# A change to a kernel

A Trainium2 kernel in Tile. Each change is traced through the code before it is run; then its result is given, and at the end why.

## The inputs

From the reference program:

~~~python
D_MODEL = 1024
BATCH = 1
SEQ = 2048
DEPTH = 1
PLE_DIM = 256
MIX_WIDTH = D_MODEL
GDN_WIDTH = MIX_WIDTH // 2
HGRN_WIDTH = MIX_WIDTH - GDN_WIDTH
HEAD_DIM = 128
GDN_HEADS = GDN_WIDTH // HEAD_DIM
HGRN_HEADS = HGRN_WIDTH // HEAD_DIM
CONV_WIDTH = 4
GDN_CHUNK = 64
HGRN_CHUNK = 16
D_FF = 4 * D_MODEL
EPS = 1e-6
OFF_GDN_QKV = 0
OFF_GDN_Z = OFF_GDN_QKV + 3 * GDN_WIDTH
OFF_GDN_A = OFF_GDN_Z + GDN_WIDTH
OFF_GDN_B = OFF_GDN_A + GDN_HEADS
OFF_HG_F = OFF_GDN_B + GDN_HEADS
OFF_HG_I = OFF_HG_F + HGRN_WIDTH
OFF_HG_Q = OFF_HG_I + HGRN_WIDTH
OFF_HG_G = OFF_HG_Q + HGRN_WIDTH
IN_COLS = OFF_HG_G + HGRN_WIDTH
kernel_name = 'hymba_gdn_hgrn2_sandwich_ple'
_drawn_inputs = setup_inputs
def setup_inputs(seed: int = 0) -> dict:
    key = jax.random.key(seed)
    ks = jax.random.split(key, 20)
    f32 = jnp.float32
    nrm = lambda k, shape, scale: scale * jax.random.normal(k, shape, f32)
    gain = lambda k, shape: 1.0 + 0.02 * jax.random.normal(k, shape, f32)
    return {
        'x': jax.random.normal(ks[0], (BATCH, SEQ, D_MODEL), f32),
        'p': jax.random.normal(ks[1], (DEPTH, BATCH, SEQ, PLE_DIM), f32),
        'pre_mix_norm': gain(ks[2], (DEPTH, D_MODEL)),
        'w_in': nrm(ks[3], (DEPTH, D_MODEL, IN_COLS), D_MODEL ** -0.5),
        'gdn_conv': nrm(ks[4], (DEPTH, CONV_WIDTH, 3 * GDN_WIDTH), CONV_WIDTH ** -0.5),
        'gdn_a_log': jnp.log(jax.random.uniform(ks[5], (DEPTH, GDN_HEADS), f32, 1.0, 16.0)),
        'gdn_dt_bias': nrm(ks[6], (DEPTH, GDN_HEADS), 0.1),
        'gdn_norm': gain(ks[7], (DEPTH, HEAD_DIM)),
        'hgrn_lb_logits': nrm(ks[8], (DEPTH, HGRN_WIDTH), 1.0),
        'hgrn_norm': gain(ks[9], (DEPTH, HEAD_DIM)),
        'w_out': nrm(ks[10], (DEPTH, MIX_WIDTH, D_MODEL), MIX_WIDTH ** -0.5),
        'post_mix_norm': gain(ks[11], (DEPTH, D_MODEL)),
        'pre_mlp_norm': gain(ks[12], (DEPTH, D_MODEL)),
        'w_mlp_up': nrm(ks[13], (DEPTH, D_MODEL, D_FF), D_MODEL ** -0.5),
        'w_mlp_down': nrm(ks[14], (DEPTH, D_FF, D_MODEL), D_FF ** -0.5),
        'post_mlp_norm': gain(ks[15], (DEPTH, D_MODEL)),
        'w_ple_proj': nrm(ks[16], (DEPTH, PLE_DIM, D_MODEL), PLE_DIM ** -0.5),
        'ple_norm': gain(ks[17], (DEPTH, D_MODEL)),
        'w_ple_gate': nrm(ks[18], (DEPTH, D_MODEL, D_MODEL), D_MODEL ** -0.5),
    }
def setup_inputs(seed=0):
    import zlib
    import numpy as np
    out = dict(_drawn_inputs(seed))
    spreads = {}
    factors = {'gdn_a_log': 4.188,
     'gdn_dt_bias': 8.0,
     'gdn_norm': 21.2,
     'hgrn_norm': 15.867,
     'post_mix_norm': 10.544,
     'pre_mlp_norm': 14.339,
     'post_mlp_norm': 18.501,
     'ple_norm': 36.394}
    for name, (base, spread) in spreads.items():
        noise = np.random.default_rng([zlib.crc32(name.encode()), seed]).standard_normal(out[name].shape)
        drawn = base * np.exp(spread * noise) if base else spread * noise
        out[name] = __import__('jax').numpy.asarray(drawn.astype(out[name].dtype))
    for name, factor in factors.items():
        out[name] = (out[name] * factor).astype(out[name].dtype)
    return out
~~~

## The kernel

This version passes the check below. Parts that the changes do not touch are left out, as marked.

~~~python
from contextlib import ExitStack
from functools import partial
import numpy as np
import concourse.bass as bass
import concourse.tile as tile
from concourse import mybir
from concourse._compat import with_exitstack
F32 = mybir.dt.float32
F32R = mybir.dt.float32r
BF16 = mybir.dt.bfloat16
U32 = mybir.dt.uint32
AF = mybir.ActivationFunctionType
ALU = mybir.AluOpType
AX = mybir.AxisListType
PSUM = bass.MemoryType.PSUM
DRAM = bass.MemoryType.DRAM
P = 128
T = 2048
D = 1024
KD = D // P
QT = 512
NQ = T // QT
NC = QT // P
# ... lines 24 to 33 left out
N_ROWS = R_CONV + 48
C_IDENT, C_NEG, C_UNIT, C_MASK = 0, 1, 3, 4
N_CONST = C_MASK + len(LEVELS)
OUT_STEPS = (1, 5) + tuple(range(7, 15)) + (15, 25)
MLP_STEPS = (1, 5) + tuple(range(7, 25, 2))
A_STEPS = ((3, 6, 7, 8, 9, 10, 12, 14) + tuple(range(16, 24)) + (24, 26, 28, 30, 32, 34, 36)
           + tuple(o for c in range(38, 50, 3) for o in (c, c + 1.5, c + 2))
# ... lines 41 to 47 stand in the diff
LAST = 44
def constants():
    j = np.arange(P)[:, None]
    i = np.arange(P)[None, :]
    c = np.zeros((P, N_CONST, P), np.float32)
    c[:, C_IDENT] = (i == j)
    c[:, C_NEG] = np.where(j <= i, 0.0, -1e30)
    c[:, C_NEG + 1] = np.where((NB - 1 - j // SB) * SB + j % SB <= i, 0.0, -1e30)
# ... lines 56 to 64 left out
def trunk(ctx, tc, x, xT, pT, vecs, w_in, w_ab, gdn_a_log, gdn_dt_bias, w_out, w_up, w_down,
          w_ple, w_gate, consts, out):
    nc = tc.nc
    V, S, G, PE = nc.vector, nc.scalar, nc.gpsimd, nc.tensor
    c0 = ctx.enter_context(tc.tile_pool(name="c0", bufs=1))
    ra = ctx.enter_context(tc.tile_pool(name="ra", bufs=10))
    wctx = ctx.enter_context(ExitStack())
    wp = wctx.enter_context(tc.tile_pool(name="wp", bufs=3, side="right"))
    st = ctx.enter_context(tc.tile_pool(name="st", bufs=2))
    cp = ctx.enter_context(tc.tile_pool(name="cp", bufs=1))
    ones = cp.tile([P, P], F32R, name="ones")
    sm = ctx.enter_context(tc.tile_pool(name="sm", bufs=3))
    sm.tile([P, 16], F32, tag="pad", name="pad", bufs=1)
    dr = ctx.enter_context(tc.tile_pool(name="dr", bufs=1, space=DRAM))
    pm = ctx.enter_context(tc.tile_pool(name="pm", bufs=2, space=PSUM))
    pp = ctx.enter_context(tc.tile_pool(name="pp", bufs=4, space=PSUM))
    ph = pp
    po = ctx.enter_context(tc.tile_pool(name="po", bufs=2, space=PSUM))
    def bank(name, pool=None):
        return (pool or pm).tile([P, QT], F32, tag="ps", name=name)
    def blk(c):
        return slice(c * P, (c + 1) * P)
    mixers = ctx.enter_context(ExitStack())
    cm = mixers.enter_context(tc.tile_pool(name="cm", bufs=1))
    cst = cm.tile([P, N_CONST, P], F32, name="cst")
    rows = cp.tile([N_ROWS, P], F32, name="rows")
    dec = c0.tile([4, 2], F32, name="dec")
    ident = cst[:, C_IDENT, :]
    negm = cst[:, C_NEG : C_NEG + 2, :]
    unit = cst[:, C_UNIT, :].rearrange("p (g i) -> p g i", i=SB)
    mask = [cst[:, C_MASK + n, : P if n else P // 2] for n in range(len(LEVELS))]
# ... lines 96 to 106 left out
    def vectors():
        ps = bank("ps_rows")
        PE.transpose(ps[:, :N_ROWS], rows, ident[:N_ROWS, :N_ROWS])
        V.tensor_copy(cols, ps[:, :N_ROWS])
        V.tensor_scalar(ple_w, cols[:, R_PLE : R_PLE + KD], 0.5, None, ALU.mult)
        V.tensor_tensor(lb, lg, lg, ALU.subtract)
        S.activation(lb, lb, AF.Exp)
        V.reciprocal(lb1, lb)
        V.tensor_tensor(lb, lb, lb1, ALU.mult)
        V.tensor_tensor(lb, lb, lb, ALU.subtract)
        V.tensor_scalar(ha, lb, -0.5, 0.5, ALU.mult, ALU.add)
        V.tensor_scalar(hna, ha, -1.0, None, ALU.mult)
        V.tensor_tensor(hb, lb, ha, ALU.add)
        S.activation(nexpa, dec[:, 0:1], AF.Exp)
        V.tensor_scalar(nexpa, nexpa, -1.0, None, ALU.mult)
    mhalf = c0.tile([P, NC], F32, name="mhalf")
    V.memset(mhalf, -0.5)
    one = cm.tile([P, P], F32, name="one")
    V.memset(one, 1.0)
    V.tensor_copy(ones, one)
    def rsqrt(v):
        G.tensor_tensor(v, v, mhalf, ALU.pow)
    def split(t, eng, raw):
        S.activation(t[:, 0], raw, AF.Copy)
# ... lines 131 to 133 left out
        raw = wp.tile([P, k, P], F32, tag="raw", name=f"raw_{name}", bufs=2)
# ... lines 135 to 146 left out
    def gemm(ps, terms):
        n = len(terms)
        for i, (a, b) in enumerate(terms):
            PE.matmul(ps, a, b, start=i == 0, stop=i == n - 1)
    def project(ps, w, xt):
        terms = []
        for k, xk in enumerate(xt):
            terms += [(w[:, 0, k, :], xk[:, 0, :]), (w[:, 0, k, :], xk[:, 1, :]), (w[:, 1, k, :], xk[:, 0, :])]
        gemm(ps, terms)
    def operand(pool, src, name, scale=None, rsb=None, raw=None, stage=None):
        if raw is None:
            raw = stage.tile([P, QT], F32, tag="ld", name=f"raw_{name}", bufs=2)
            nc.sync.dma_start(raw, src)
        if scale is not None:
            V.scalar_tensor_tensor(raw, raw, scale, rsb, ALU.mult, ALU.mult)
        t = pool.tile([P, 2, QT], F32R, tag="ring", name=name)
# ... lines 163 to 166 left out
    def split_in_place(t):
        S.activation(t[:, 0], plain(t), AF.Copy)
# ... lines 169 to 178 left out
    def spread(m, name):
        rd = dr.tile([1, QT], F32, name=f"rd_{name}")
        nc.sync.dma_start(rd.rearrange("o (p n) -> (o p) n", n=NC), m)
        return rd
    def spread_load(rd, name, pool=None, tag="rsb", bufs=2):
        rsb = (pool or st).tile([P, QT], F32, tag=tag, name=f"rsb_{name}", bufs=bufs)
        nc.sync.dma_start(rsb, rd.broadcast_to([P, QT]))
        return rsb
    def row_norm(acc, scale, eps, name):
        out = []
        for _ in norm_steps(acc, scale, eps, name, out.append):
            pass
        return out[0]
    def tok(q):
        return slice(q * QT, (q + 1) * QT)
# ... lines 194 to 198 left out
    def norm_steps(acc, scale, eps, name, done, pool=None):
# ... lines 200 to 202 left out
        ps = bank(f"nrm_{name}", pool or pp)
        PE.matmul(ps, ones, hl[:, 0, :], start=True, stop=False)
        PE.matmul(ps, ones, hl[:, 1, :], start=False, stop=True)
        row = acc[0:1, :]
        S.activation(row, ps[0:1, :], AF.Copy)
# ... lines 208 to 213 left out
        V.tensor_scalar(m, m, scale, eps, ALU.mult, ALU.add)
# ... lines 215 to 219 left out
    def stage_ple(i, name):
        raw = wp.tile([P, KD, P], F32, tag="raw", name=f"raw_{name}", bufs=2)
        nc.sync.dma_start(raw.rearrange("p (d k) n -> p d k n", k=2),
                          w_ple[4 * i : 4 * i + 4].rearrange("d p k n -> p d k n"))
        def ready(eng):
            w = wp.tile([P, 2, KD, P], F32R, tag="whl", name=f"w_{name}")
            for half in range(2):
                sl = slice(half * KD // 2, (half + 1) * KD // 2)
                split(w[:, :, sl], eng, raw[:, sl])
            return w
        return ready
    def embed(q, d, w, pt, pool=None):
        ps = bank(f"mme_{q}_{d}", pool)
        project(ps, w[:, :, 2 * (d % 4) : 2 * (d % 4) + 2], pt)
        return ps
    def evacuate(q, d, ps, accs, pool, bufs, sq=None):
        e = pool.tile([P, QT], F32, tag="ld", name=f"e{q}_{d}", bufs=bufs)
        S.activation(e, ps, AF.Copy)
        accs[q] = squares(accs[q], ps, d, f"e{q}", scratch=sq)
        return lambda: nc.sync.dma_start(ed[q][d], e)
    def embed_tile(q, d, w, pt, accs, pool, bufs):
        return evacuate(q, d, embed(q, d, w, pt), accs, pool, bufs)
    ctx.enter_context(tc.manual_schedule(engines={mybir.EngineType.PE}))
    x_r, xts, accs = {}, {0: []}, {0: None, 1: None}
# ... lines 244 to 248 left out
    def mix_operands(q):
        xin[q] = []
        for k in range(KD):
            t = next_pool().tile([P, 2, QT], F32R, tag="ring", name=f"mixT{q}_{k}")
            nc.sync.dma_start(plain(t), mixd[q][k])
            split_in_place(t)
            xin[q].append(t)
# ... lines 256 to 260 left out
            raw = wp.tile([P, KD, P], F32, tag="raw", name=f"raw_out{j}", bufs=2)
            nc.sync.dma_start(raw, w_out[order[j][1]])
            staged_out[j] = raw
    def ready_out(j):
# ... lines 265 to 271 left out
        raw = staged_out.pop(j)
        if q < RAW:
            split(w, V, raw)
        else:
            nc.sync.dma_start(w[:, 1].bitcast(F32), rests[d])
            S.activation(w[:, 0], raw, AF.Copy)
# ... lines 278 to 282 left out
    clock, agenda = [0], {}
    def tick():
        for gen in agenda.pop(clock[0], ()):
            next(gen, None)
        clock[0] += 1
    def half():
        for gen in agenda.pop(clock[0] - 0.5, ()):
            next(gen, None)
    def stage(name, src, k=KD):
        raw = wp.tile([P, k, P], F32, tag="raw", name=f"raw_{name}", bufs=2)
        nc.sync.dma_start(raw, src)
        def ready():
            w = wp.tile([P, 2, k, P], F32R, tag="whl", name=f"w_{name}")
            split(w, V, raw)
            return w
        return ready
    staged, split_w = {}, {}
    with ExitStack() as ectx:
        es = ectx.enter_context(tc.tile_pool(name="es", bufs=1))
        ET = mybir.EngineType
        with tc.manual_schedule(engines={ET.SP, ET.Activation, ET.DVE}):
# ... lines 304 to 330 stand in the diff
            def make(i):
                q, d = todo[i]
# ... lines 333 to 339 stand in the diff
            def scale(k):
                V.scalar_tensor_tensor(xraw[:, k], xraw[:, k], col(R_PREMIX + k), rsb, ALU.mult, ALU.mult)
            def ready_x0(k):
                t = ra.tile([P, 2, QT], F32R, tag="ring", name=f"xt0_{k}")
# ... lines 344 to 402 stand in the diff
        mp = mctx.enter_context(tc.tile_pool(name="mp", bufs=1))
        m2 = mctx.enter_context(tc.tile_pool(name="m2", bufs=2))
        def flat(t):
            return t.rearrange("p a b -> p (a b)")
        def mt(name, tag, bufs=1, shape=(P, NC, P)):
            return mp.tile(list(shape), F32, tag=tag, name=name, bufs=bufs)
        hist = mp.tile([P, 12, 3], F32, name="hist")
# ... lines 410 to 421 left out
        def x_scale(q):
            ss2 = sm.tile([P, 2, NC], F32, tag="ss2", name=f"ss2_x{q}")
            rows4 = x[tok(q), :].rearrange("(p c) d -> p c d", c=NC)
            halves, loaded = [(c, a) for c in range(NC) for a in range(2)], []
            for i in range(len(halves) + 1):
                if i < len(halves):
                    c, a = halves[i]
                    t = m2.tile([P, QT], F32, tag="ld", name=f"xs{q}_{c}_{a}", bufs=2)
                    nc.sync.dma_start(t, rows4[:, c, a * QT : (a + 1) * QT])
                    loaded.append(t)
                if i:
                    c, a = halves[i - 1]
                    t = loaded.pop(0)
                    S.activation(t, t, AF.Square, accum_out=ss2[:, a, c : c + 1])
                yield
            ss = c0.tile([P, NC], F32, tag="ss", name=f"ss_x{q}", bufs=2)
            V.tensor_tensor(ss, ss2[:, 0, :], ss2[:, 1, :], ALU.add)
            V.tensor_scalar(ss, ss, 1.0 / D, EPS, ALU.mult, ALU.add)
            rsqrt(ss)
            yield
            x_r[q] = spread(ss, f"x{q}")
        def decays(ps, q):
            gb = mt(f"gb_{q}", "gb", 1, (36, QT))
            sp = m2.tile([4, QT], F32, tag="tmp", name=f"sp_{q}")
            se = m2.tile([4, QT], F32, tag="th", name=f"se_{q}")
            S.activation(sp, ps[0:4, :], AF.Identity, bias=dec[:, 1:2])
            V.memset(gb, 0.0)
            S.activation(gb[32:36, :], ps[32:36, :], AF.Tanh, scale=0.5)
            V.tensor_scalar(gb[32:36, :], gb[32:36, :], 0.5, 0.5, ALU.mult, ALU.add)
            V.scalar_tensor_tensor(se, sp, -1.0, sp, ALU.mult, ALU.max)
            S.activation(se, se, AF.Exp, scale=-1.0)
# ... lines 453 to 460 stand in the diff
            nc.sync.dma_start(gd, gb[0:4, :])
            yield
            back = mt(f"gbb_{q}", "gbb", 1, (36, QT // 2))
            V.tensor_copy(back.rearrange("p (n b i) -> p n b i", b=NB, i=SB), odd_back(gb))
            ps = bank(f"ps_gb_{q}", ph)
            for c in range(NC):
                PE.transpose(ps[:, c * 36 : (c + 1) * 36], back[:, blk(c // 2)] if c % 2 else gb[:, blk(c)],
                             ident[:36, :36])
            gcol = sm.tile([P, NC, 36], F32, tag="gcol", name=f"gcol_{q}", bufs=2)
            V.tensor_copy(gcol.rearrange("p c n -> p (c n)"), ps[:, : NC * 36])
            V.tensor_scalar(gcol[:, :, 4:8], gcol[:, :, 0:4], -1.0, None, ALU.mult)
            decay[q][1] = gcol
# ... lines 473 to 479 left out
        def conv_silu(ps, j, name, tag, bufs, back):
            acc = m2.tile([P, QT], F32, tag="tmp", name=f"acc_{name}")
            S.activation(acc, ps, AF.Copy, scale=col(R_CONV + 36 + j))
            S.activation(hist[:, j, :], ps[:, QT - 3 :], AF.Copy)
# ... lines 484 to 494 left out
            call(clock[0] + 1, last)
# ... lines 496 to 504 left out
        def turned(src, name, pool=None):
            ps = bank(f"t_{name}", pool)
            for c in range(NC):
                PE.transpose(ps[:, blk(c)], src[:, blk(c)], ident)
# ... lines 509 to 513 left out
        def finish(q, h, pso, zt, extra, eps, n):
            og = st.tile([P, QT], F32, tag="late", name=f"og_{n}")
            sq = st.tile([P, QT], F32, tag="acc", name=f"osq_{n}", bufs=3)
            S.activation(sq, pso, AF.Square, scale=P ** -0.5)
# ... lines 518 to 521 left out
            yield from norm_steps(sq, 1.0, eps, n, rd.append)
            yield
            rsb = spread_load(rd[0], n)
            yield
            V.scalar_tensor_tensor(og, og, col(R_GNORM if h < 4 else R_HNORM), rsb, ALU.mult, ALU.mult)
# ... lines 527 to 529 left out
        def rows_of(g):
            return slice(g * SB, (g + 1) * SB)
        def gdn_mixer(q, h, live):
            n = f"g{q}_{h}"
            gf = mt(f"gf_{n}", "gf")
            nc.sync.dma_start(flat(gf), decay[q][0][h : h + 1, :].broadcast_to([P, QT]))
            yield
# ... lines 537 to 542 stand in the diff
            S.activation(cd, glast, AF.Exp)
            V.tensor_tensor(tail, glast, gc, ALU.subtract)
            S.activation(tail, tail, AF.Exp)
            e = mt(f"e_{n}", "e")
            V.tensor_tensor(by_pair(e), by_pair(gf), negm[:, None].broadcast_to([P, NC // 2, 2, P]), ALU.add)
# ... lines 548 to 553 stand in the diff
            rk = sm.tile([P, NC], F32, tag="rk", name=f"rk_{n}")
            cc = sm.tile([P, NC], F32, tag="cc", name=f"cc_{n}")
            ncc = sm.tile([P, NC], F32, tag="ncc", name=f"ncc_{n}")
            inv = sm.tile([P, NC], F32, tag="inv", name=f"inv_{n}")
            psk = turned(kT, f"k{n}", pp)
            ktail = mt(f"kt_{n}", "ktail", 2)
            for c in range(NC):
                junk = m2.tile([P, P], BF16, tag="jk", name=f"jk_{n}_{c}")
                S.activation(junk, psk[:, blk(c)], AF.Square, accum_out=ssk[:, c : c + 1])
            for c in range(NC):
                S.activation(ktail[:, c, :], psk[:, blk(c)], AF.Copy, scale=tail[:, c : c + 1])
# ... lines 565 to 569 left out
            V.tensor_tensor(cc, rk, rk, ALU.mult)
            V.tensor_tensor(cc, cc, beta, ALU.mult)
            V.tensor_scalar(ncc, cc, -1.0, None, ALU.mult)
            V.tensor_tensor(inv, ssk, rk, ALU.mult)
            yield
            qT = live.pop("q")
            q2 = m2.tile([P, QT], F32, tag="q2", name=f"q2_{n}")
            S.activation(q2, qT, AF.Square, scale=(EPS * P) ** 0.5)
            u = mt(f"u_{n}", "u")
            qk = mt(f"qk_{n}", "qk", 2)
            for c in range(0, NC, 2):
                ps = bank(f"kk_{n}_{c}", pp).rearrange("p (a b i) -> p a b i", a=2, b=2)
                for a in range(2):
                    sl = blk(c + a)
                    PE.matmul(ps[:, a, 0, :], kT[:, sl], kT[:, sl], start=True, stop=True)
                    PE.matmul(ps[:, a, 1, :], kT[:, sl], qT[:, sl], start=True, stop=True)
# ... lines 586 to 591 left out
            V.tensor_tensor(even(kT), even(kT), even(flat(gf)), ALU.mult)
            V.tensor_tensor(odd(kT), odd(kT), odd_back(flat(gf)), ALU.mult)
            V.tensor_tensor(qT, qT, flat(gf), ALU.mult)
            kg, qg = kT, qT
            yield
            psv = turned(live.pop("v"), f"v{n}", pp)
            vt = mt(f"vt_{n}", "vt", 2)
            S.activation(flat(vt), psv, AF.Copy)
# ... lines 600 to 605 left out
            for g in range(NB):
                S.activation(um[5][rows_of(g), :, rows_of(g ^ 1)], up[rows_of(g), :, g % 2, rows_of(g ^ 1)], AF.Copy)
            for a in range(2):
                S.activation(um[6][halves[a], :, halves[1 - a]], up[halves[a], :, a, halves[1 - a]], AF.Copy)
            sys = mt(f"sys_{n}", "sys", 1, (P, SB, SB))
            nc.sync.dma_start(
                flat(sys), ud.rearrange("c b j i -> (c b) (j i)")[:, None, :].broadcast_to([NC * NB, GR, SB * SB]))
# ... lines 613 to 628 left out
                    yield
            xd = dr.tile([NC, NB, SB, SB], F32, name=f"xd_{n}")
            nc.sync.dma_start(xd.rearrange("c b (g j) i -> (c b g) (j i)", g=GR), flat(xs))
            yield
            xt = mt(f"xt_{n}", "xt", 1, (P, NC, P // 2))
            xn = mt(f"xn_{n}", "xn", 1, (P, NC, P // 2))
            G.memset(xt, 0.0)
# ... lines 636 to 642 stand in the diff
                    PE.matmul(out[:, p], lhsT[:, p], rhs[:, p], start=True, stop=True)
            def two(t):
                return t.rearrange("p (n two) i -> p n (two i)", two=2)
            def pair_bank(name):
                return bank(f"{name}_{n}", pp)[:, : QT // 2].rearrange("p (a i) -> p a i", a=2)
            psp = pair_bank("psp5")
            pairs(psp, um[5], two(xn))
            for g in range(NB):
                S.activation(part[5][rows_of(g), :, rows_of(g ^ 1)], psp[rows_of(g), :, rows_of(0 if g % 2 else 3)],
                             AF.Copy)
            yield
            psx, pst = pair_bank("psx5"), pair_bank("pst5")
            pairs(psx, two(xt), part[5])
            pairs(pst, part[5], two(xt))
            for g, to in ((1, 0), (2, 1)):
                V.tensor_copy(by_pair(xn)[rows_of(g), :, g // 2, rows_of(to)], psx[rows_of(g), :, rows_of(3 * to)])
            for g in range(NB):
                at_b = rows_of(1 + g % 2)
                S.activation(two(xt)[rows_of(g), :, at_b], pst[rows_of(g), :, at_b], AF.Copy)
            yield
            psp = pair_bank("psp6")
            pairs(psp, um[6], two(xn))
            for a in range(2):
                S.activation(part[6][halves[1 - a], :, halves[a]], psp[halves[1 - a], :, halves[a]], AF.Copy)
            yield
            psd = pair_bank("psd6")
            pairs(psd, part[6], two(xt))
            xf = by_pair(xt_full)
            for a in range(2):
                S.activation(xt_full[halves[a], :, halves[a]], xt[halves[a]], AF.Copy)
            for a in range(2):
                S.activation(xf[halves[a], :, a, halves[1 - a]], psd[halves[a], :, halves[a]], AF.Copy)
            yield
            pso = bank(f"pso_{n}", po)
            for c in range(NC):
                s = state[h]
                psa = bank(f"psa_{n}_{c}", pp)[:, :P]
                PE.matmul(psa, kg[:, blk(c)], s, start=True, stop=True)
                r = m2.tile([P, P], F32, tag="r", name=f"r_{n}_{c}", bufs=1)
                V.scalar_tensor_tensor(r, vt[:, c, :], inv[:, c : c + 1], psa, ALU.mult, ALU.subtract)
                yield
# ... lines 684 to 690 stand in the diff
                s2 = mp.tile([P, P], F32, tag=f"S{h}", name=f"S_{n}_{c}", bufs=2)
                V.scalar_tensor_tensor(s2, s, cd[:, c : c + 1], pss, ALU.mult, ALU.add)
                PE.matmul(pso[:, blk(c)], s, qg[:, blk(c)], start=True, stop=False)
                PE.matmul(pso[:, blk(c)], w, qk[:, c, :], start=False, stop=True)
                state[h] = s2
                yield
            yield from finish(q, h, pso, live.pop("z"), q2, EPS * EPS * P, n)
# ... lines 698 to 704 left out
        def fold(dst, src, func, scale=1.0):
            for odd in range(2):
                t = src.rearrange("p (n two t) -> p n two t", two=2, t=P)[:, :, odd]
                S.activation(dst[:, odd * QT // 2 : (odd + 1) * QT // 2].rearrange("p (n t) -> p n t", t=P),
                             t[:, :, ::-1] if odd else t, func, scale=scale)
        def hgrn_mixer(q, h, live):
            n = f"h{q}_{h}"
            f, qk, v, zt = (live.pop(x) for x in ("f", "qk", "v", "z"))
            qq, k = qk[:, 0], qk[:, 1]
            att = mt(f"att_{n}", "att")
            columns_of = flat(att)
# ... lines 716 to 721 left out
            S.activation(by_half(both[:, 0], 1), side(qq, QT, 1, True), AF.Copy)
# ... lines 723 to 728 left out
            S.activation(by_half(both[:, 1], 2), side(qq, QT, 2, True), AF.Copy)
            yield
            for lev, s in enumerate(LEVELS):
# ... lines 732 to 735 left out
                if lev == 1:
                    ps0 = bank(f"at_{n}_d", ph)[:, : QT // 2]
                    PE.matmul(ps0, one, own, start=True, stop=True)
                    ps1 = bank(f"at_{n}_{lev}", ph).rearrange("p (c n) -> p c n", c=NC)
                    for c in range(NC):
                        PE.matmul(ps1[:, c, :], k[:, blk(c)], both[:, :, c * P // 2 : (c + 1) * P // 2],
                                  start=True, stop=True)
                    chunks = ps1.rearrange("p (a b) n -> p a b n", a=2)
                    eye = bass.AP(ident.tensor, ident.offset, [list(ident.ap[0]), [1, 2], [0, 2], [2, P // 2], [1, 1]])
# ... lines 745 to 749 left out
                else:
                    ps = bank(f"at_{n}_{lev}", ph)[:, : QT // 2].rearrange("p (a b n) -> p a b n", a=2, b=2)
                    for c in range(2):
                        queries = bass.AP(qq.tensor, qq.offset + c * P + s,
                                          [list(qq.ap[0]), [QT // 2 - s, 2], [2 * s, P // (2 * s)], [1, s]])
                        PE.matmul(ps[:, :, c, :], keys[:, blk(c)], queries, start=True, stop=True)
                late, early = (side(g, nb, 1, x).broadcast_to([P, 2, m, s]) for x in (True, False))
                V.tensor_tensor(side(k, QT, s, False), side(k, QT, s, False), late, ALU.mult)
                if 2 * s < P:
                    keys = m2.tile([P, QT // 2], F32, tag="keys", name=f"keys_{n}_{lev}")
                    S.activation(keys.rearrange("p (n a s) -> p a n s", a=2, s=2 * s), side(k, QT, 2 * s, False), AF.Copy)
# ... lines 761 to 771 left out
            S.activation(flat(kt), turned(k, f"hk{n}", ph), AF.Copy)
            yield
            pso = bank(f"pso_{n}", po)
            for c in range(NC):
# ... lines 776 to 778 left out
                pss = bank(f"pss_{n}_{c}", ph)
                PE.matmul(pss[:, :P], kt[:, at_c, :], v[:, at_c, :], start=True, stop=True)
                s2 = mp.tile([P, P], F32, tag=f"S{4 + h}", name=f"S_{n}_{c}", bufs=2)
                V.scalar_tensor_tensor(s2, s, g[:, at_c : at_c + 1], pss[:, :P], ALU.mult, ALU.add)
                PE.matmul(pso[:, blk(c)], s, qq[:, blk(at_c)][:, way], start=True, stop=False)
                PE.matmul(pso[:, blk(c)], v[:, at_c, :], att[:, at_c, way], start=False, stop=True)
# ... lines 785 to 795 left out
        def to_f(ps, q, h, g, b):
# ... lines 797 to 801 left out
            S.activation(f, th, AF.Identity, scale=ha[:, h : h + 1], bias=hb[:, h : h + 1])
            S.activation(qk[:, 1], th, AF.Identity, scale=hna[:, h : h + 1], bias=ha[:, h : h + 1])
            b["f"], b["qk"] = f, qk
        def to_i(ps, q, h, g, b):
            iT = m2.tile([P, QT], F32, tag="tmp", name=f"iT_h{q}_{h}")
            fold(iT, ps, AF.Copy)
            b["i"] = iT
        def turn_i(q, h, b):
            n = f"h{q}_{h}"
            v = m2.tile([P, NC, P], F32, tag="v", name=f"v_{n}", bufs=2)
            S.activation(flat(v), turned(b.pop("i"), f"i{n}", ph), AF.Copy)
            b["v"] = v
            yield
        def to_hq(ps, q, h, g, b):
            fold(b["qk"][:, 0], ps, AF.Silu)
        def to_hg(ps, q, h, g, b):
# ... lines 818 to 823 stand in the diff
                agenda.setdefault(t + o, []).append(gen)
        def call(t, fn):
            def once():
                fn()
                yield
            at(t, once(), (0,))
        STEPS = SPT = 3
        for q in range(NQ):
            works.append((f"ab{q}", "ab", w_ab, q, None, None, None, None))
            for h in range(4):
                g, b = {}, {}
                t = SPT * len(works)
                for j, then in KINDS:
                    works.append((f"{j}_{q}_{h}", f"in{j + h}", w_in[j + h], q, h, then, g, b))
                a_steps, b_steps = (A_LAST, B_LAST) if (q, h) == (NQ - 1, 3) else (A_STEPS, B_STEPS)
                if h:
                    a_steps = A_AHEAD + a_steps[2:]
                at(t, gdn_mixer(q, h, g), a_steps)
                at(t, turn_i(q, h, b), I_STEPS)
                at(t, hgrn_mixer(q, h, b), b_steps)
        last = t + LAST
        def stage_work(j):
            if j < len(works) and works[j][3] == 0:
                staged[j] = stage(works[j][0], works[j][2])
        def split_work(j):
            if j < len(works):
                split_w[j] = staged.pop(j)() if j in staged else reload(works[j][1], works[j][0])
        def keep_work(j):
            if works[j][3] == 0:
                keep(works[j][1], split_w[j])
        def load_x(q):
            rsb = spread_load(x_r[q], f"x{q}", m2, "rsx", 1)
            raws = {}
            def load(k):
                raws[k] = m2.tile([P, QT], F32, tag="ld", name=f"raw_xt{q}_{k}", bufs=2)
                nc.sync.dma_start(raws[k], xT[blk(k), tok(q)])
            def scale(k):
                V.scalar_tensor_tensor(raws[k], raws[k], col(R_PREMIX + k), rsb, ALU.mult, ALU.mult)
            def ready(k):
                t = ra.tile([P, 2, QT], F32R, tag="ring", name=f"xt{q}_{k}")
                split(t, V, raws.pop(k))
                xts[q].append(t)
# ... lines 866 to 869 left out
            for k in (2, 4):
                t = wp.tile([P, 2, QT], F32, tag="raw", name=f"raw_xt{q}_{k}", bufs=2)
                nc.sync.dma_start(t, xT[k * P : (k + 2) * P, tok(q)].rearrange("(k p) t -> p k t", p=P))
                raws[k], raws[k + 1] = t[:, 0], t[:, 1]
            for k in (0, 1):
                scale(k)
# ... lines 876 to 878 left out
            for k in range(2, KD):
                scale(k)
# ... lines 881 to 886 left out
        def down_sums(g):
            a = [wp.tile([P, 2, QT], F32, tag="raw", name=f"wd{g}_{i}", bufs=2) for i in range(2)]
            for i in range(2):
                nc.sync.dma_start(a[i].rearrange("p c n -> p (c n)"), w_down[blk(g + i * FF // P // 2), :])
# ... lines 891 to 905 left out
        for g, t in enumerate(starts):
            at(t, down_sums(g), (0, 4, 6, 10))
        for q in range(1, NQ):
            at(per_q * (q - 1) + 30, x_scale(q), range(0, 22, 2))
            at(per_q * q, load_x(q), range(-9, 0))
            call(per_q * q, boundary)
        for q in range(2):
            at(0, norm_steps(accs[q], 1.0 / D, EPS, f"e{q}", partial(ple_r.__setitem__, q)),
               [9 + 6 * q + i for i in (0, 2, 4, 5, 6)])
        with tc.manual_schedule(engines={mybir.EngineType.SP}):
            assert (works[1][0], works[0][2]) == ("4_0_0", w_ab)
            stage_work(2)
            for j, (name, key, src, q, h, then, g, b) in enumerate(works):
# ... lines 919 to 921 left out
                ps = bank(f"mm_{name}")
                w, xt = split_w.pop(j), xts[q]
                terms = []
                for k, xk in enumerate(xt):
                    terms += [(w[:, 0, k, :], xk[:, 0, :]), (w[:, 0, k, :], xk[:, 1, :]), (w[:, 1, k, :], xk[:, 0, :])]
                nt = len(terms)
                for s in range(SPT):
                    for i in range(s * nt // SPT, (s + 1) * nt // SPT):
                        if i == (2 * s + 1) * nt // (2 * SPT):
# ... lines 931 to 937 stand in the diff
            qs = (2, 3)
            ple = [stage_ple(i, f"pleb{i}") for i in range(2)]
            pts = {q: [operand(ra, pT[blk(k), tok(q)], f"pT{q}_{k}", stage=m2) for k in range(2)] for q in qs}
            ple = [w(V) for w in ple]
            fill = [(q, d) for q in qs for d in range(KD)]
            accs, store = {q: None for q in qs}, None
            at(clock[0], mix_operands(0), (1, 2, 3, 4, 6, 7, 9, 11))
            call(clock[0] + 2, partial(stage_out, 0))
            call(clock[0] + 5, partial(ready_out, 0))
            call(clock[0] + 6, partial(stage_out, 1))
            call(clock[0] + 13, partial(ready_out, 1))
            call(clock[0] + 14, partial(stage_out, 2))
            held = {}
            def first_outs():
                for j in range(2):
                    ps = held[j] = bank(f"mmo_0_{j}")
                    w = ready.pop(j)
                    for i in range(3 * KD):
                        k, term = i // 3, i % 3
                        PE.matmul(ps, w[:, term // 2, k, :], xin[0][k][:, term % 2, :], start=i == 0, stop=i == 3 * KD - 1)
# ... lines 958 to 960 left out
            while clock[0] <= last or len(held) < 2 or 1 in ready:
                if fill:
                    q, d = fill.pop(0)
                    new = embed_tile(q, d, ple[d // 4], pts[q], accs, m2, 2)
# ... lines 965 to 967 left out
                    if d == KD - 1:
                        at(clock[0], norm_steps(accs[q], 1.0 / D, EPS, f"e{q}", partial(ple_r.__setitem__, q)),
# ... lines 970 to 979 left out
    second.append(ctx.enter_context(tc.tile_pool(name="rb", bufs=18, reuse_waits="tile")))
    f2 = ctx.enter_context(tc.tile_pool(name="f2", bufs=1, reuse_waits="tile"))
    octx = ctx.enter_context(ExitStack())
    tp = octx.enter_context(tc.tile_pool(name="tp", bufs=2, reuse_waits="tile"))
    beat = [0]
    def later(gen, offsets):
        for o in offsets:
            agenda.setdefault(clock[0] + o, []).append(gen)
    def mm(ps, a, b, start, stop):
# ... lines 989 to 991 left out
        PE.matmul(ps, a, b, start=start, stop=stop)
    def product(ps, w, xt, start=True, stop=True):
        terms = []
        for wk, xk in zip(w, xt):
# ... lines 996 to 1008 left out
    def rstd_steps(acc, scale, eps, name, done, pool=None, home=None, wait=False):
# ... lines 1010 to 1012 left out
        ps = bank(f"nrm_{name}", pool or pp)
        PE.matmul(ps, ones, hl[:, 0, :], start=True, stop=False)
        PE.matmul(ps, ones, hl[:, 1, :], start=False, stop=True)
        r = home() if home else st.tile([P, QT], F32, tag="rsb", name=f"r_{name}", bufs=2)
        t = st.tile([P, QT], F32, tag="sq", name=f"rr_{name}", bufs=1)
        V.tensor_scalar(acc, ps, scale, eps, ALU.mult, ALU.add)
        S.activation(r, acc, AF.Ln)
        S.activation(r, r, AF.Exp, scale=-0.5)
# ... lines 1021 to 1027 left out
    def row_of(rows, q):
        def store(r):
            rows[q] = dr.tile([1, QT], F32, name=f"row{len(kept_rows)}")
            kept_rows.append(rows[q])
# ... lines 1032 to 1034 left out
    def residual(q, y_of, rsb, skip, gain, dst, name, sums=None):
# ... lines 1036 to 1038 left out
        for d in range(KD):
# ... lines 1040 to 1044 left out
            V.scalar_tensor_tensor(y, y, col(gain + d), rsb, ALU.mult, ALU.mult)
            V.tensor_tensor(y, y, xk, ALU.add)
            put = dst[d], y
            if sums is not None:
                total = squares(total, y, d, f"{sums}{q}")
# ... lines 1050 to 1053 left out
    def normed(q, ys, acc, skip, gain, dst, name, sums=None, pool=None):
        rd = []
        yield from rstd_steps(acc, 1.0 / D, EPS, f"{name}{q}", rd.append, pool)
        total = yield from residual(q, lambda d: ys[d], rd[0], skip, gain, dst, name, sums)
        if sums is not None:
            yield from rstd_steps(total, 1.0 / D, EPS, f"{sums}{q}", partial(h1_r.__setitem__, q), pool,
                                  lambda: tp.tile([P, QT], F32, tag="rsn", name=f"rn{q}"))
    o_r = {}
    def passed(q):
        rsb = spread_load(o_r[q], f"po{q}")
# ... lines 1064 to 1067 left out
        total = yield from residual(q, y_of, rsb, lambda d: xT[blk(d), tok(q)], R_POSTMIX, h1d[q], "p", "h")
        yield from rstd_steps(total, 1.0 / D, EPS, f"h{q}", row_of(h1_r, q), po, wait=True)
    def summed(q):
# ... lines 1071 to 1077 left out
        yield from rstd_steps(total, 1.0 / D, EPS, f"o{q}", row_of(o_r, q), po, wait=True)
# ... lines 1079 to 1083 left out
    def moving(half, n, k, raw):
        x = next_pool().tile([P, 2, QT], F32R, tag="ring", name=f"t{n}_{half}_{k}")
        split(x, V, raw)
        tops[half][n].append(x)
# ... lines 1088 to 1099 left out
    def up_operands(half, rsb):
# ... lines 1101 to 1104 left out
        for k in range(KD // 2):
# ... lines 1106 to 1109 left out
            for b, s, kk in ((b12, 1, k), (b22, 1, k + KD // 2), (b11, 0, k), (b21, 0, k + KD // 2)):
# ... lines 1111 to 1113 left out
                V.scalar_tensor_tensor(b(), b(), col(R_PREMLP + kk), rsb[s], ALU.mult, ALU.mult)
# ... lines 1115 to 1132 left out
    def once(make):
        kept = []
        def get():
            if not kept:
                kept.append(make())
# ... lines 1138 to 1150 left out
    for j, (q, d) in enumerate(order):
# ... lines 1152 to 1160 left out
            u_raw = [wp.tile([P, 2, QT], F32, tag="raw", name=f"u_raw{i}", bufs=2) for i in range(2)]
# ... lines 1162 to 1180 left out
        if j in held:
            ps = held.pop(j)
        else:
            ps = bank(f"mmo_{q}_{d}", pp)
            product(ps, columns(ready.pop(j)), xin[q])
        y = ytile(f"yo{q}_{d}") if q < 2 else tp.tile([P, QT], F32, tag="stg", name=f"yo{q}_{d}")
        S.activation(y, ps, AF.Copy)
# ... lines 1188 to 1191 left out
        ys.append(y)
        if d == KD - 1 and q < 2:
            later(normed(q, ys, acc, lambda d, q=q: xT[blk(d), tok(q)], R_POSTMIX, h1d[q], "o", "h"), OUT_STEPS)
# ... lines 1195 to 1200 left out
    octx.close()
    ctx.enter_context(tc.manual_schedule(engines={mybir.EngineType.SP}))
    bp = []
    def block(name):
        return bp[0].tile([P, 2, KD // 2, P], F32R, tag="blk", name=name)
# ... lines 1206 to 1253 left out
    def down_quadrant(i, j, g):
        return w_down[blk(g + NG * j), i * D // 2 : (i + 1) * D // 2]
# ... lines 1256 to 1271 left out
    def up(half, g, x, between, together=False):
# ... lines 1273 to 1279 left out
        pools = (pp, pp, pm, po, pp, pp, pm, po)
        seven = (("11", "11"), ("12", "21"), ("2", "2"), ("3", "3"), ("22", "4"), ("1", "1"), ("4", "22"))
        for i, (w, m) in enumerate(seven):
            for gen in between.get(i, ()):
                next(gen, None)
            if i == 2 and stored:
                next(stored.pop(0), None)
# ... lines 1287 to 1289 left out
            if together and i == 2:
                rest = seven[2:]
                sums = [bank(f"u{w}_{n}", pool) for (w, m), pool in zip(rest, pools[2:])]
                for k in range(KD // 2):
                    for ps, (w, m) in zip(sums, rest):
                        product(ps, columns(x[w])[k : k + 1], t[m][k : k + 1], k == 0, k == KD // 2 - 1)
            if together and i >= 2:
                ps = sums[i - 2]
            else:
                ps = bank(f"u{w}_{n}", pools[i])
                product(ps, columns(x[w]), t[m])
            if i == 0:
                c["u"] = ytile(f"u_{n}")
                S.activation(c["u"], ps, AF.Copy)
# ... lines 1304 to 1322 left out
        stored.append(gen)
# ... lines 1324 to 1330 left out
    ring = {}
    def down_pair(half, j):
# ... lines 1333 to 1336 left out
        a = bp[0].tile([P, 2, QT], F32R, tag="blk", name=f"da_{half}_{j}")
# ... lines 1338 to 1340 left out
        else:
            raw = plain(a)
            tile, at = sumd[wn, g]
            nc.sync.dma_start(raw, tile[:, at * QT : (at + 1) * QT])
        b = bp[0].tile([P, 2, QT], F32R, tag="blk", name=f"db_{half}_{j}")
# ... lines 1346 to 1348 left out
        ring[half, j] = a, b
# ... lines 1350 to 1353 left out
    def down(half, between):
# ... lines 1355 to 1357 left out
        def close(s, tiles):
            for d, t in enumerate(tiles):
                acc[s] = squares(acc[s], t, f"{len(y)}_{d}", f"y{qs[s]}", G)
# ... lines 1361 to 1364 left out
        def copies(ps, n):
            y[n] = [ytile(f"y{n}_{half}_{d}") for d in range(4)]
            for t, b in zip(y[n], ps):
                S.activation(t, b, AF.Copy)
        def sums(ps, n, m):
# ... lines 1370 to 1373 left out
        for i, (wn, hn) in enumerate(DOWN):
            first = STRASSEN_DOWN or i % 2 == 0
            final = STRASSEN_DOWN or i % 2 == 1
            if first:
                odd = (i if STRASSEN_DOWN else i // 2) % 2
                ps = [bank(f"d{half}_{i}_{d}", (pm, pm, po, po)[d] if odd else pp) for d in range(4)]
            for g in range(NG):
                j = i * NG + g
                if j == 2:
                    next(stored.pop(0), None)
# ... lines 1384 to 1386 left out
                a, b = ring.pop((half, j))
                for d in range(4):
                    mm(ps[d], a[:, 0, blk(d)], b[:, 0, :], first and g == 0, False)
                    mm(ps[d], a[:, 0, blk(d)], b[:, 1, :], False, False)
                    mm(ps[d], a[:, 1, blk(d)], b[:, 0, :], False, final and g == NG - 1)
            if STRASSEN_DOWN:
                if i == 0:
                    copies(ps, "u")
                elif i == 1:
                    sums(ps, "11", "u")
                    close(0, y["11"])
                elif i == 2:
                    sums(ps, "u", "u")
                elif i == 3:
                    sums(ps, "22", "u")
# ... lines 1402 to 1423 left out
            t = next_pool().tile([P, 2, QT], F32R, tag="ring", name=f"h2T{q}_{k}")
# ... lines 1425 to 1450 left out
    bp.append(ctx.enter_context(tc.tile_pool(name="bp", bufs=10, side="right", reuse_waits="tile")))
# ... lines 1452 to 1491 left out
        t = bp[0].tile([P, 2, QT], F32, tag="blk", name=f"eg{q}_{d}")
# ... lines 1493 to 1495 left out
    rsb = {q: spread_load(ple_r[q], f"pg{q}", None, "acc", 3) for q in (0, 1)}
    es, puts = {(q, 0): embedded(q, 0, rsb[q]) for q in (0, 1)}, []
    for half in range(2):
# ... lines 1499 to 1502 left out
        for d in range(KD):
# ... lines 1504 to 1507 left out
            if d + 1 == KD and half == 0:
                rsb = {q: spread_load(ple_r[q], f"pg{q}", None, "acc", 3) for q in (2, 3)}
# ... lines 1510 to 1537 left out
def kernel(x, p, pre_mix_norm, w_in, gdn_conv, gdn_a_log, gdn_dt_bias, gdn_norm, hgrn_lb_logits,
# ... lines 1539 to 1551 left out
        ("w_in", tiles(np.concatenate([w[:, :2048], w[:, 2056:]], axis=1))),
        ("w_ab", tiles(ab)[0]),
# ... lines 1554 to 1559 left out
    for name, v in given:
        v = np.ascontiguousarray(v)
        arrays[f"in_{name}_dram"] = v
        args.append(nc.dram_tensor(f"in_{name}_dram", v.shape, mybir.dt.from_np(v.dtype),
                                   kind="ExternalInput").ap())
    args.append(nc.dram_tensor("out_0_dram", (D, T), F32, kind="ExternalOutput").ap())
# ... lines 1566 to 1569 left out
~~~

## The check

Each version is built for the chip and then run in the instruction-level simulator with its race detector on. The run must end, and the outputs must be finite and agree with the reference within bounds. A version can fail by a data race, a semaphore race, a deadlock, NaN or inf, wrong values, a read of memory that it has not written, or a refusal by the build. The simulator fills memory that was never written with NaN and refuses most reads of bytes that still belong to an earlier tile. Tile gives a tile its slot at its first write; tiles of one tag take their slots in the order in which the code first writes them, while other ready work may be reordered; a deadlock over slots is found when the kernel is built.

## Change 1, to the kernel above

~~~diff
--- before.py
+++ after.py
@@ -41,7 +41,7 @@
            + (50, 52, 54, 56, 57, 58, 60, 61))
 I_STEPS = (22,)
 B_STEPS = (24, 26, 28, 30, 32, 34, 36, 38, 40, 42, 43, 44, 45, 46, 48, 50, 52, 53, 54, 56, 57)
-A_AHEAD = (-8, -6)
+A_AHEAD = (-8, -5)
 A_LAST = (A_STEPS[:16] + (24, 25, 27, 28, 29, 30, 31) + tuple(range(32, 44))
           + (44, 46, 48, 49, 50, 51, 53, 54))
 B_LAST = tuple(range(24, 38)) + (39, 41, 42, 43, 44, 46, 47)
@@ -304,27 +304,28 @@
             ple0 = stage_ple(0, "plea0")
             praw = [es.tile([P, 2, QT], F32, name=f"praw{q}") for q in range(2)]
             nc.sync.dma_start(praw[0], pT[:, tok(0)].rearrange("(k p) t -> p k t", p=P))
-            rows4 = x[tok(0), :].rearrange("(p c) d -> p c d", c=NC)
+            rows4 = x[tok(0), :].rearrange("(c p) d -> p c d", c=NC)
             xs = es.tile([P, NC, D], F32, name="xs")
             for c in range(0, NC, 2):
                 nc.sync.dma_start(xs[:, c : c + 2], rows4[:, c : c + 2])
             nc.sync.dma_start(praw[1], pT[:, tok(1)].rearrange("(k p) t -> p k t", p=P))
-            ple1 = stage_ple(1, "plea1")
             nc.sync.dma_start(ident, consts[:, C_IDENT])
             nc.sync.dma_start(rows, vecs)
+            ple1 = stage_ple(1, "plea1")
             xraw = es.tile([P, KD, QT], F32, name="xraw")
-            def load_x0(k):
+            for k in range(0, KD, 2):
                 nc.sync.dma_start(xraw[:, k : k + 2],
                                   xT[k * P : (k + 2) * P, tok(0)].rearrange("(k p) t -> p k t", p=P))
-            load_x0(0)
-            load_x0(2)
+            staged[0] = stage("ab0", w_ab)
             nc.sync.dma_start(dec[:, 0:1], gdn_a_log.rearrange("o h -> h o"))
             nc.sync.dma_start(dec[:, 1:2], gdn_dt_bias.rearrange("o h -> h o"))
+            staged[1] = stage("4_0_0", w_in[4])
+            nc.sync.dma_start(cst[:, C_NEG:], consts[:, C_NEG:])
             ss = c0.tile([P, NC], F32, tag="ss", name="ss_x0", bufs=2)
             def token_squares(c):
                 S.activation(xs[:, c], xs[:, c], AF.Square, accum_out=ss[:, c : c + 1])
             todo = [(0, d) for d in range(4)] + [(1, d) for d in range(4)] + [(q, d) for d in range(4, KD) for q in range(2)]
-            homes = (pm, pm, pp, pp, pp, pp, po, po, pp, pp, pp, pp, po, po, pp, pp)
+            homes = (pm, pm, pp, pp, pp, pp, po, pp, pp, pp, pp, po, pp, pp, pp, pp)
             ple, pts, sums, stores = [ple0(V), None], [None, None], {}, []
             def tokens(q):
                 pts[q] = [operand(ra, None, f"pT{q}_{k}", raw=praw[q][:, k]) for k in range(2)]
@@ -333,7 +334,7 @@
                 sums[i] = embed(q, d, ple[d // 4], pts[q], homes[i])
             def take(i):
                 q, d = todo[i]
-                stores.append(evacuate(q, d, sums.pop(i), accs, es, 12,
+                stores.append(evacuate(q, d, sums.pop(i), accs, es, 10,
                                        lambda: es.tile([P, QT], F32, tag="sqe", name=f"sqe_{i}", bufs=3)))
             def put():
                 stores.pop(0)()
@@ -344,59 +345,60 @@
                 split(t, V, xraw[:, k])
                 xts[0].append(t)
             tokens(0)
-            make(0)
-            make(1)
-            tokens(1)
+            for i in range(4):
+                make(i)
             token_squares(0)
             token_squares(1)
-            make(2)
-            make(3)
             take(0)
-            take(1)
             token_squares(2)
             token_squares(3)
             V.tensor_scalar(ss, ss, 1.0 / D, EPS, ALU.mult, ALU.add)
             rsqrt(ss)
-            x_r[0] = spread(ss, "x0")
-            rsb = spread_load(x_r[0], "x0")
-            staged[0] = stage("ab0", w_ab)
-            load_x0(4)
-            load_x0(6)
-            for i in range(4, 8):
+            tokens(1)
+            vectors()
+            for i in range(4, 7):
                 make(i)
-            vectors()
+            take(1)
+            diag = es.tile([P, NC, P], F32, name="diag")
+            for c in range(NC):
+                V.tensor_scalar(diag[:, c], ident, ss[:, c : c + 1], None, ALU.mult)
+            rsb = bank("ps_rsb", po)
+            for c in range(NC):
+                PE.matmul(rsb[:, blk(c)], one, diag[:, c], start=True, stop=True)
+            make(7)
+            ple[1] = ple1(V)
             take(2)
+            scale(0)
+            scale(1)
+            ready_x0(0)
             take(3)
-            ple[1] = ple1(V)
-            staged[1] = stage("4_0_0", w_in[4])
-            nc.sync.dma_start(cst[:, C_NEG:], consts[:, C_NEG:])
-            for i in range(8, 12):
+            for i in range(8, 11):
                 make(i)
+                scale(i - 6)
+                ready_x0(i - 7)
                 take(i - 4)
                 put()
             split_w[0] = staged.pop(0)()
+            make(11)
+            scale(5)
+            ready_x0(4)
+            take(7)
             make(12)
+            scale(6)
+            ready_x0(5)
+            take(8)
             make(13)
-            scale(0)
-            scale(1)
-            ready_x0(0)
-            take(8)
+            scale(7)
+            ready_x0(6)
+            take(9)
             make(14)
-            scale(2)
-            ready_x0(1)
-            take(9)
+            ready_x0(7)
+            split_w[1] = staged.pop(1)()
+            take(10)
             make(15)
-            for k in range(2, KD):
-                if k + 1 < KD:
-                    scale(k + 1)
-                ready_x0(k)
+            for i in range(11, 16):
+                take(i)
                 put()
-                if k == 4:
-                    split_w[1] = staged.pop(1)()
-                if k in (5, 7):
-                    take(10 + (k - 5) // 2)
-            for i in range(12, 16):
-                take(i)
             while stores:
                 put()
     with mixers as mctx:
@@ -453,8 +455,13 @@
             S.activation(se, se, AF.Ln, bias=1.0)
             V.scalar_tensor_tensor(sp, sp, 0.0, se, ALU.max, ALU.add)
             V.tensor_scalar(sp, sp, nexpa, None, ALU.mult)
+            behind = ExitStack()
+            if q:
+                yield
+                behind.enter_context(tc.issue_after(turns[-1]))
             for c in range(NC):
                 V.tensor_tensor_scan(gb[0:4, blk(c)], one[0:4, :], sp[:, blk(c)], 0.0, ALU.mult, ALU.add)
+            behind.close()
             gd = dr.tile([4, QT], F32, name=f"gd{q}")
             decay[q] = [gd, None]
             yield
@@ -537,6 +544,9 @@
             gcol = decay[q][1]
             gc = gcol[:, :, h : h + 1].rearrange("p c o -> p (c o)")
             beta = gcol[:, :, 32 + h : 33 + h].rearrange("p c o -> p (c o)")
+            behind = ExitStack()
+            if copies:
+                behind.enter_context(tc.issue_after(copies[-1]))
             cd = sm.tile([P, NC], F32, tag="cd", name=f"cd_{n}")
             tail = sm.tile([P, NC], F32, tag="tail", name=f"tail_{n}")
             glast = gf[:, :, P - 1]
@@ -548,6 +558,7 @@
             for c in range(NC):
                 S.activation(e[:, c, :], e[:, c, :], AF.Exp, bias=gcol[:, c, 4 + h : 5 + h])
             S.activation(gf, gf, AF.Exp)
+            behind.close()
             yield
             kT = live.pop("k")
             ssk = sm.tile([P, NC], F32, tag="ssk", name=f"ssk_{n}")
@@ -636,7 +647,7 @@
             for g in range(NB):
                 nc.sync.dma_start(xt[rows_of(g), :, rows_of(g % 2)], xd[:, g].rearrange("c j i -> j c i"))
             yield
-            V.transpose(flat(xn), flat(xt))
+            turns.append(V.transpose(flat(xn), flat(xt)).ins)
             yield
             def pairs(out, lhsT, rhs):
                 for p in range(2):
@@ -684,7 +695,7 @@
                 psb = bank(f"psb_{n}_{c}", pp)[:, :P]
                 PE.matmul(psb, xt_full[:, c, :], r, start=True, stop=True)
                 w = m2.tile([P, P], F32, tag="w", name=f"w_{n}_{c}")
-                S.activation(w, psb, AF.Copy, scale=cc[:, c : c + 1])
+                copies.append(S.activation(w, psb, AF.Copy, scale=cc[:, c : c + 1]).ins)
                 yield
                 pss = bank(f"psc_{n}_{c}", pp)[:, :P]
                 PE.matmul(pss, ktail[:, c, :], w, start=True, stop=True)
@@ -818,6 +829,7 @@
             b["z"] = gate(ps, f"gh{q}_{h}")
         KINDS = ((4, to_k), (0, to_q), (8, to_v), (12, to_z), (16, to_f), (20, to_i), (24, to_hq), (28, to_hg))
         decay = {}
+        copies, turns = [], []
         works = []
         def at(t, gen, offsets):
             for o in offsets:
@@ -931,7 +943,7 @@
                             half()
                         PE.matmul(ps, *terms[i], start=i == 0, stop=i == nt - 1)
                     if s == SPT - 1 and h is None:
-                        at(clock[0], decays(ps, q), (0, 2, 4, 5) if q else (0, 2, 5))
+                        at(clock[0], decays(ps, q), (0, 2.5, 3, 5) if q else (0, 2, 5))
                     tick()
                     if s == SPT - 1 and h is not None:
                         then(ps, q, h, g, b)
~~~

### Trace

**Step 1. The hunks, in order.**
- `A_AHEAD` second entry goes from -6 to -5. It only moves an agenda slot.
- The prologue's DMA order changes. `rows4` becomes `"(c p) d -> p c d"`. `xraw` is loaded whole, and `staged[0]`, `staged[1]` and `cst[:, C_NEG:]` move up. This touches the SP queue and tag `raw` in `wp`.
- `homes` changes: po holds 6 and 11, pm holds 0 and 1, pp holds the other twelve.
- `take` uses `bufs` 10 instead of 12 for tag `ld` in `es`.
- The prologue's order of `make`, `take`, `scale` and `ready_x0` is rewritten. `spread` and `spread_load` give way to `diag` plus matmuls into `ps_rsb` in po. This touches the pm, pp and po banks and tag `ring` in `ra`.
- `decays` gets an extra yield and `issue_after(turns[-1])`.
- `gdn_mixer` gets `issue_after(copies[-1])`.
- `turns` and `copies` are recorded and created, and the decays offsets become (0, 2.5, 3, 5).

**Step 2. Is the new norm row laid out in the right token order?**
`xs[p, c]` now holds token c*128+p, and `accum_out=ss[:, c : c + 1]` keeps that. `diag[:, c]` is `ident` scaled per partition by `ss[:, c]`. `one`.T @ `diag[:, c]` gives `ss[i, c]` in column i of every partition, written at `rsb[:, blk(c)]`, which is column c*128+i. That is token order, the order of `xT[..., tok(0)]`. The four matmuls write disjoint columns of one bank, each opening and closing its own group. Clearing written-bits does not clear data, as the Trainium skill's PSUM page states, so earlier blocks stay intact. `scale` then has one tensor input in PSUM (`rsb`) and one in SBUF, which is legal. The values are right.

**Step 3. Inputs moved earlier or later.**
`vectors()` reads `rows`, `ident` and `dec`, whose DMAs are all written above it. `diag` reads `ident` and `ss` after `rsqrt(ss)`. `col(...)` in `scale` comes from `cols`, written in `vectors()`, which now precedes `scale(0)`. `one` is written by `V.memset(one, 1.0)` before the prologue. Nothing is read unwritten.

**Step 4. Tag `raw`, two slots, on SP.**
The order is ple0, ple1, ab0, 4_0_0. ab0 waits for `ple0(V)`, which is early. 4_0_0 waits for `ple1(V)`, which needs neither a later SP DMA nor the `cst[:, C_NEG:]` load. The `dec` loads sit before `staged[1]`, so `vectors()` is not held behind it. No cycle arises here.

**Step 5. Tag `ld` in `es`, ten slots.**
Tile n needs the put of tile n-10. Three puts occur in the loop over 8..10, so e10, e11 and e12 have theirs. Each pass of the final loop takes and then puts: e13 needs put 3, issued after take(11); e15 needs put 5, issued after take(13). Ten slots suffice.

**Step 6. PSUM pools up to make(13).**
- pm: tiles 0 and 1, then `ps_rows`, which needs take(0). That take is issued earlier.
- po: tile 6, then `ps_rsb`, then 11, which needs take(6). That comes at the end of pass i=10, before `make(11)`.
- pp (four slots): 2, 3, 4, 5, then 7. `make(7)` is written before `take(2)`. On ACT, only take(1) and the `ple1` split stand before take(2), and neither needs make(7). PE merely waits.
- 8 needs take(3), 9 needs take(4), 10 needs take(5), 12 needs take(7), 13 needs take(8). All of these are written first.
- After `make(13)` the four pp slots hold 9, 10, 12 and 13. Hence make(14), whose `homes[14]` is pp, needs one of those evacuated. The first such evacuation is take(9).

**Step 7. Tag `ring` in `ra`: do ten slots carry the new interleaving?**
`ra` is opened with `bufs=10`. First writes in order:
- `tokens(0)`: pT0_0, pT0_1 (2).
- `tokens(1)`: pT1_0, pT1_1 (4).
- `ready_x0(0)` (5); the loop passes i=8, 9, 10 add xt0_1, xt0_2, xt0_3 (8).
- After make(11), xt0_4 (9). After make(12), xt0_5 (10).
- After make(13), `ready_x0(6)` asks for an eleventh slot.

Which earlier tile can be dead by then? The xt0 tiles are operands of the later projections of q = 0, so none of them is. pT0_k is read by every `embed` with q = 0. `todo` from index 8 on is (0,4), (1,4), (0,5), (1,5), (0,6), (1,6), (0,7), (1,7), so index 14 is (0,7) and index 15 is (1,7). pT0 is last read by make(14), and pT1 by make(15). Therefore xt0_6 cannot get a slot until make(14) has run.

**Step 8. Does make(14) need anything behind `ready_x0(6)`?**
The lines read:
`scale(7)` / `ready_x0(6)` / `take(9)` / `make(14)`.
`ready_x0(6)` runs `split(t, V, xraw[:, k])`, whose first line is `S.activation(t[:, 0], raw, AF.Copy)`, so the slot-taking write is on ACT. `take(9)` runs `evacuate`, which has `S.activation(e, ps, AF.Copy)`, also on ACT. The block stands in `manual_schedule(engines={ET.SP, ET.Activation, ET.DVE})`, so ACT keeps the written order, and PE is held likewise by the outer `manual_schedule`.

The chain is:
- the ACT copy for xt0_6 waits for pT0's release;
- that release waits for make(14);
- make(14) waits for a pp bank among 9, 10, 12 and 13;
- all four are freed only by takes that follow the xt0_6 copy on ACT.

The cycle is closed. Could another slot break it? pT1 lives until make(15), which stands behind make(14) on PE. po is no way out, since the printed `homes` puts 14 in pp. In the earlier code `make(14)` and `make(15)` both stood before `ready_x0(2)` and the later ones, with take(8) and take(9) ahead of them, so the eleventh ring tile never preceded its releaser.

**Step 9. The remaining hunks.**
`turns[-1]` is read only for q ≥ 1. Whether an earlier mixer has reached its transpose by then follows from agenda clocks of the previous q, which run well before. `copies` is guarded by `if copies`. Both edges go from an earlier instruction to later ones on the same engine, so they add no backward edge. `half()` pops clock - 0.5, so an offset of 2.5 is honoured. Nothing here comes before the prologue's cycle.

**Step 10. Weighing.**
The norm row, the `es` slots and the moved DMAs close. The `ring` and pp slots form a cycle that every schedule with ACT in written order meets, and slot deadlocks are found at build. The one reservation is whether `manual_schedule` keeps strict written order on ACT; its name and its use point that way. The forecast is a deadlock at xt0_6.

Verdict before the run: it deadlocks (chance of passing: 6 in 100).

### Result

The version deadlocked.

~~~text
DeadlockException: Deadlock detected!
Tile raw_8_0_0_606 (needed by I-607, InstDMACopy from kernel.py::293) is waiting for a slot of tag 'raw' of pool 'wp' (bufs=2); all of that tag's slots are held by raw_0_0_0_601, raw_4_0_0_262.
Tile xt0_6_491 (needed by I-492, InstActivation from kernel.py::130) is waiting for a slot of tag 'ring' of pool 'ra' (bufs=10); all of that tag's slots are held by pT0_0_271, pT0_1_274, pT1_0_315, pT1_1_318, xt0_0_390, xt0_1_406, xt0_2_422, xt0_3_439, xt0_4_459, xt0_5_475.
Tile mme_0_7_499 (needed by I-500, InstMatmult from kernel.py::150) is waiting for a slot of tag 'ps' of pool 'pp' (bufs=4); all of that tag's slots are held by mme_0_5_431, mme_0_6_467, mme_1_4_414, mme_1_6_483.
If the tiles on a line above must be live at the same time, raise bufs= for their tag or give some of them another tag.
  line 1578, in kernel: with tile.TileContext(nc) as tc:
~~~

## Trying a fix

Steps 7 and 8 found this: `xt0_6` waits for `pT0_0` or `pT0_1` in `ring` (bufs=10), while `mme_0_7` waits in `pp` (bufs=4) behind `take(9)`. The `raw_8_0_0` line only follows. The repair must put `take(9)` and `make(14)` before `ready_x0(6)`.

~~~diff
--- before.py
+++ after.py
@@ -390,7 +390,7 @@
             make(13)
             scale(7)
-            ready_x0(6)
             take(9)
             make(14)
+            ready_x0(6)
             ready_x0(7)
             split_w[1] = staged.pop(1)()
~~~

`take(9)` frees a `pp` bank without a new ring tile, so `make(14)` runs and releases both pT0 slots. Those two carry `xt0_6` and `xt0_7`, and `take(10)` then frees a bank for `make(15)`. The tenth `ld` tile, `e1_5`-side of the count, needs no put, so ten slots still suffice. The remaining risk is a fault hidden later, in the `issue_after` edges or left-out lines; it weighs little against counts that close. Chance of passing: 84 in 100.

The patched version passed the check.

The run confirms that the reordered lines break the cycle; it was not run on a chip. The patch cures the fault and gives up issuing the `xt0_6` copy ahead of `take(9)`. "The repair must put `take(9)` and `make(14)`" is too strong: `make(14)` runs on PE, so moving it changes no ACT order. The tenth `ld` tile is `e1_4`, not "`e1_5`-side". No run tested the `issue_after` hunks alone.

## Why change 1 failed

The rule comes from the check and the code: a tile gets its slot at its first write, and under this `manual_schedule` a first write that waits on ACT holds back all ACT work written after it. No evacuation that the releasing matmul needs may therefore stand behind it.

Before the change, `take(8)`, `make(14)`, `take(9)` and `make(15)` all stood before `ready_x0(2)`, so the last readers of pT0 and pT1 were already supplied with banks.

On a chip. The build stops while the instructions are being ordered, so no program exists and nothing reaches a chip.

The trace in hindsight. Steps 7 and 8 decided it, and the message confirms their counts.

Step 6 is false in "On ACT, only take(1) and the `ple1` split stand before take(2)". The four `token_squares`, `take(0)`, the splits of `ple0(V)` and `tokens`, and the activations in `vectors()` stand there too. None of them needs `make(7)`, so its conclusion holds.

Step 10's reservation about ACT's order under `manual_schedule` is settled by the result. Step 9 took the `turns[-1]` timing from agenda clocks that it did not work out. The patched version keeps those hunks.

To carry over. When a prologue under a manual schedule is reordered, count the first writes of each tag against `bufs`, find the last reader of the tile whose slot the next one needs, and check that this reader needs nothing, directly or through other waits, that is issued behind the waiting write on that write's engine.
